# A change to a kernel

A Trainium2 kernel in raw Bass. Each change is traced through the code before it is run; then its result is given, and at the end why.

## The inputs

From the reference program:

~~~python
D_MODEL = 2048
BATCH = 1
SEQ = 512
DEPTH = 1
DEC_BATCH = 8
DEC_SEQ = 8
PAST_LEN = 4096
PAGE_SIZE = 128
D_MIX = D_MODEL
HEAD_DIM = 128
A_WIDTH = D_MIX // 2
A_HEADS = A_WIDTH // HEAD_DIM
B_WIDTH = D_MIX - A_WIDTH
B_GROUPS = B_WIDTH // HEAD_DIM
CHUNK = 128
CONV_W = 3
D_FF = ((8 * D_MODEL) // 3 + 255) // 256 * 256
IN_COLS = 2 * A_WIDTH + 3 * B_WIDTH
EPS = 1e-6
kernel_name = "hybrid_chunk_sgu_shortconv_convffn_step"
_drawn_inputs = setup_inputs
def setup_inputs(seed: int = 0) -> dict:
    key = jax.random.key(seed)
    ks = jax.random.split(key, 24)
    f32 = jnp.float32
    nrm = lambda k, s, sc=1.0: (jax.random.normal(k, s, f32) * sc)
    gain = lambda k, s: 1.0 + 0.1 * jax.random.normal(k, s, f32)
    return {
        "x_prompt": nrm(ks[0], (BATCH, SEQ, D_MODEL)),
        "x_sample": nrm(ks[1], (DEC_BATCH, DEC_SEQ, D_MODEL)),
        "state_conv_mix": nrm(ks[2], (DEPTH, DEC_BATCH, CONV_W - 1, B_WIDTH)),
        "state_conv_ffn": nrm(ks[3], (DEPTH, DEC_BATCH, CONV_W - 1, D_FF)),
        "norm_mix_g": gain(ks[4], (DEPTH, D_MODEL)),
        "w_in": nrm(ks[5], (DEPTH, D_MODEL, IN_COLS), D_MODEL ** -0.5),
        "sgu_norm_g": gain(ks[6], (DEPTH, A_WIDTH)),
        "w_s": nrm(ks[7], (DEPTH, A_HEADS, CHUNK, CHUNK), CHUNK ** -0.5),
        "b_s": gain(ks[8], (DEPTH, A_HEADS, CHUNK)),
        "conv_mix_w": nrm(ks[9], (DEPTH, CONV_W, B_WIDTH), CONV_W ** -0.5),
        "conv_mix_b": nrm(ks[10], (DEPTH, B_WIDTH), 0.01),
        "out_norm_a_g": gain(ks[11], (DEPTH, A_WIDTH)),
        "out_norm_b_g": gain(ks[12], (DEPTH, B_WIDTH)),
        "w_out": nrm(ks[13], (DEPTH, D_MIX, D_MODEL), D_MIX ** -0.5),
        "norm_ffn_g": gain(ks[14], (DEPTH, D_MODEL)),
        "w_gate": nrm(ks[15], (DEPTH, D_MODEL, D_FF), D_MODEL ** -0.5),
        "w_up": nrm(ks[16], (DEPTH, D_MODEL, D_FF), D_MODEL ** -0.5),
        "conv_ffn_w": nrm(ks[17], (DEPTH, CONV_W, D_FF), CONV_W ** -0.5),
        "conv_ffn_b": nrm(ks[18], (DEPTH, D_FF), 0.01),
        "w_down": nrm(ks[19], (DEPTH, D_FF, D_MODEL), D_FF ** -0.5),
        "final_norm_g": gain(ks[20], (D_MODEL,)),
    }
def setup_inputs(seed=0):
    import zlib
    import numpy as np
    out = dict(_drawn_inputs(seed))
    spreads = {}
    factors = {'conv_mix_b': 8.0, 'conv_ffn_b': 8.0}
    for name, (base, spread) in spreads.items():
        noise = np.random.default_rng([zlib.crc32(name.encode()), seed]).standard_normal(out[name].shape)
        drawn = base * np.exp(spread * noise) if base else spread * noise
        out[name] = __import__('jax').numpy.asarray(drawn.astype(out[name].dtype))
    for name, factor in factors.items():
        out[name] = (out[name] * factor).astype(out[name].dtype)
    return out
~~~

## The kernel

This version passes the check below. Parts that the changes do not touch are left out, as marked.

~~~python
from contextlib import ExitStack
import concourse.bass as bass
from concourse import mybir
F32 = mybir.dt.float32
F32R = mybir.dt.float32r
ALU = mybir.AluOpType
ACT = mybir.ActivationFunctionType
ds = bass.ds
P = 128
def build_layer(nc, x_prompt, x_sample, state_conv_mix, state_conv_ffn, norm_mix_g, w_in, sgu_norm_g,
                w_s, b_s, conv_mix_w, conv_mix_b, out_norm_a_g, out_norm_b_g, w_out, norm_ffn_g,
                w_gate, w_up, conv_ffn_w, conv_ffn_b, w_down, final_norm_g,
                y_prompt, y_sample, new_mix_prompt, new_ffn_prompt, new_mix_sample, new_ffn_sample,
                new_chunk_v):
    _, SEQ, DM = x_prompt.shape
    NB, NS, _ = x_sample.shape
    FF = w_gate.shape[2]
    AW = sgu_norm_g.shape[1]
    assert w_s.shape[2] == P and AW % P == 0 and conv_mix_b.shape[1] == AW and DM == 2 * AW
    SAMP = NB * NS
    T = SEQ + SAMP
    HALF = T // 2
    KT = DM // P
    HEADS = AW // P
    TB = SEQ // P
    FT = FF // P
    NBLK = FT // 2
# ... lines 28 to 33 left out
    ROWS = 2 + 2 * NB
    EPS = 1e-6
    ctx = ExitStack()
    with ctx:
        def psum(name, shape):
            return ctx.enter_context(nc.psum_tensor(name, shape, F32))
        def sem(name):
            return ctx.enter_context(nc.semaphore(name))
# ... lines 42 to 44 left out
        place = [base]
        def sb(name, shape, dt=F32, at=None):
            n = 4
            for s in shape[1:]:
                n *= s
            n = -(-n // 32) * 32
            off = place[0] if at is None else at
            if at is None:
                place[0] += n
                assert place[0] <= base + ARENA, (name, place[0] - base)
            return nc.alloc_sbuf_tensor_at(name, shape, dt, offset=off)
        h_at = place[0]
        h_hi = sb("h_hi", [P, KT, T], F32R)
        h_lo = sb("h_lo", [P, KT, T], F32R)
        X = sb("X", [P, KT, T])
# ... lines 60 to 64 left out
        ffn_rows = sb("ffn_rows", [P, ROWS, FT], at=n_at)
        ffn_stage = sb("ffn_stage", [FT, ROWS, P], at=n_at + 4096)
        mix_stage = sb("mix_stage", [P, 2, P], at=n_at + 14336)
        raw = sb("raw", [P, 2, PK, P])
        w_at = place[0]
        w_hi = sb("w_hi", [P, 4, PK, P], F32R)
        w_lo = sb("w_lo", [P, 4, PK, P], F32R)
        q_at = place[0]
        x_nat.append(sb("x_nat2", [P, DM], at=q_at))
        wsT = sb("wsT", [P, HEADS, P])
        ws_blk = sb("ws_blk", [SAMP, HEADS, NB, NS])
        bias_b = sb("bias_b", [P, HEADS, P])
        act_hi = sb("act_hi", [P, 2, T], F32R, at=q_at)
        act_lo = sb("act_lo", [P, 2, T], F32R, at=q_at + 8 * T)
        out_nat = sb("out_nat", [P, TB + 1, DM], at=h_at)
        scaled = sb("scaled", [P, T])
        u_gelu = sb("u_gelu", [P, T])
        prod_at = place[0]
# ... lines 83 to 91 stand in the diff
        cv = sb("cv", [P, CV])
        vn_at = place[0]
        vn = sb("vn", [P, T])
# ... lines 95 to 101 stand in the diff
        mixst_nat = sb("mixst_nat", [P, P])
        mixst = sb("mixst", [P, 2 * NB, HEADS])
        ffnv = sb("ffnv", [P, 4 + 2 * NB, FT])
# ... lines 105 to 110 left out
        blk_mask = small[0:SAMP, 24:24 + NB]
        xg_bufs = [scaled, u_gelu, rms, rb]
        fin_g = [scaled, u_gelu]
        fin_sq = [sq, prod]
        G_MIX, G_FFN, G_FIN, G_SGU, G_OUT, MIX_W, MIX_B = 0, 16, 32, 48, 56, 72, 96
        ps = psum("ps", [P, 8, 512])
        def pair(p, half):
            return ps[:, 2 * p + half, 0:HALF]
        T_BANK, SSQ_BANK, MIX_BANK = 4, 5, 6
        t_samp = ps[0:SAMP, 7, 0:128]
        ssq_samp = ps[:, 7, 128:192]
# ... lines 122 to 127 left out
        down_added = sem("down_added")
        xnat_landed = [sem(f"xnat_landed{i}") for i in range(TB + 1)]
        consts_ready = sem("consts_ready")
        gain_landed = sem("gain_landed")
        vecs_landed = sem("vecs_landed")
        late_landed = sem("late_landed")
        vec_t = sem("vec_t")
        vec_ready = sem("vec_ready")
        x_t = sem("x_t")
        xT_copied = sem("xT_copied")
        xg_ready = sem("xg_ready")
# ... lines 139 to 144 stand in the diff
        resid_in = sem("resid_in")
        ssq_done = sem("ssq_done")
        rms_ready = sem("rms_ready")
# ... lines 148 to 150 left out
        acc_done = sem("acc_done")
        param_t = sem("param_t")
        param_ready = sem("param_ready")
# ... lines 154 to 164 left out
        y_sq = sem("y_sq")
# ... lines 166 to 170 left out
        z_ready = sem("z_ready")
        pads_ready = sem("pads_ready")
        rows_saved = sem("rows_saved")
# ... lines 174 to 177 left out
        up_read = sem("up_read")
# ... lines 179 to 181 left out
        rows_t = sem("rows_t")
        rows_staged = sem("rows_staged")
# ... lines 184 to 204 left out
        def xg_of(kq, n):
            return xg_bufs[kq][:, 0:4 * n].rearrange("p (k t) -> p k t", k=4)
# ... lines 207 to 212 left out
        def _(sp):
            def load(q, c, src, first=False):
# ... lines 215 to 219 left out
                sp.dma_start(dst, src).then_inc(raw_landed[c % 2], 16)
# ... lines 221 to 227 left out
            sp.dma_start(vec_nat[0:KT, :], norm_mix_g[0].rearrange("(t c) -> t c", c=P)).then_inc(gain_landed, 16)
            for tb in range(TB + 1):
                if tb < TB:
                    sp.dma_start(x_nat[tb][:, :], xp[tb * P:(tb + 1) * P, :]).then_inc(xnat_landed[tb], 16)
                else:
                    sp.dma_start(x_nat[tb][0:SAMP, :], xs).then_inc(xnat_landed[tb], 16)
# ... lines 234 to 256 left out
            for d in range(4):
                load(blk_q(NBLK) + d, d, down(NBLK - 1, d))
# ... lines 259 to 265 left out
            sp.wait_ge(stored, 3 * 16)
        @block.gpsimd
        def _(pool):
            g = nc.gpsimd
            g.memset(ident[:, :], 0.0).then_inc(consts_ready, 1)
            g.memset(ones[:, :], 1.0).then_inc(consts_ready, 1)
            g.memset(small[:, :], EPS).then_inc(consts_ready, 1)
            g.memset(zpad[:, :], 0.0).then_inc(consts_ready, 1)
            pool.wait_ge(consts_ready, 4)
            g.affine_select(out=ident[:, :], in_=ident[:, :], compare_op=ALU.not_equal, fill=1.0, base=0,
                            pattern=[[-1, P]], channel_multiplier=1).then_inc(consts_ready, 1)
            g.memset(blk_mask, 1.0).then_inc(consts_ready, 1)
            pool.wait_ge(consts_ready, 6)
            g.affine_select(out=blk_mask, in_=blk_mask, compare_op=ALU.is_ge, fill=0.0, base=0,
                            pattern=[[-NS, NB]], channel_multiplier=1).then_inc(consts_ready, 1)
# ... lines 281 to 289 stand in the diff
                                    ALU.subtract).then_inc(xlo_pool, 1)
            pool.wait_ge(x_t, 4 * (TB + 1))
            pool.wait_ge(ssqn_ready, TB + 1)
            g.memset(acc[:, :], 0.0).then_inc(acc_done, 1)
# ... lines 294 to 302 left out
            g.dma_start(scratch, X[:, :, :].rearrange("p k t -> p (k t)")).then_inc(scratch_out, 16)
            def square_sum(k, done, count):
                pool.wait_ge(*done)
                g.tensor_tensor(psq[:, :], X[:, ds(k, 1), :].rearrange("p a t -> p (a t)"),
                                X[:, ds(k, 1), :].rearrange("p a t -> p (a t)"), ALU.mult).then_inc(acc_done, 1)
                pool.wait_ge(acc_done, count + 1)
                g.tensor_tensor(acc[:, :], acc[:, :], psq[:, :], ALU.add).then_inc(acc_done, 1)
                pool.wait_ge(acc_done, count + 2)
            pool.wait_ge(acc_done, 1)
            for i in range(2):
                square_sum(i, (gelu_done, i + 1), 2 * i + 1)
            pool.wait_ge(param_ready, 2)
            g.affine_select(out=wsT[:, :, :], in_=wsT[:, :, :], compare_op=ALU.is_ge, fill=0.0, base=0,
# ... lines 316 to 323 stand in the diff
                    pool.wait_ge(v_ready, i * 2 + (s + 1))
                    g.dma_start(vc[:, ds(i * (2 * P) + s * P, P)], v_nat[0:SAMP, s, TB, :]).then_inc(v_out[s], 16)
            def conv_pads(k, src):
                pool.wait_ge(pads_free(k), k)
                g.tensor_copy(zs[:, :, 0:2], src).then_inc(pads_ready, 1)
            def pads_free(k):
                return conv_done
            def save_rows(k, dst, i):
                pool.wait_ge(z_ready, k + 1)
                g.tensor_copy(dst[:, 0:2, ds(i, 1)].rearrange("p r a -> p (r a)"), zpad[:, SEQ:SEQ + 2])
                g.tensor_copy(dst[:, 2:, ds(i, 1)].rearrange("p (b k) a -> p b (k a)", b=NB),
                              zs[:, :, NS:NS + 2]).then_inc(rows_saved, 1)
            def mix_state(i):
                return mixst[:, :, ds(i, 1)].rearrange("p (b k) a -> p b (k a)", b=NB)
            def ffn_state(f):
                return ffnv[:, 4:, ds(f, 1)].rearrange("p (b k) a -> p b (k a)", b=NB)
            pool.wait_ge(vec_ready, 3)
            g.tensor_copy(zs[:, :, 0:2], mix_state(0)).then_inc(pads_ready, 1)
            save_rows(0, mix_rows, 0)
            with pool.Fori(1, HEADS) as i:
                conv_pads(i, mix_state(i))
                save_rows(i, mix_rows, i)
            for s in range(4):
# ... lines 347 to 352 stand in the diff
                conv_pads(f + HEADS, ffn_state(f))
                save_rows(f + HEADS, ffn_rows, f)
            pool.wait_ge(rms_ready, 3 + KT)
            g.memset(acc[:, :], 0.0).then_inc(facc_done, 1)
            pool.wait_ge(rows_staged, 1)
            g.dma_start(new_ffn_prompt[0, 0].rearrange("r (t c) -> t r c", c=P), ffn_stage[:, 0:2, :]).then_inc(rows_out, 16)
            g.dma_start(new_ffn_sample[0].rearrange("b k (t c) -> t (b k) c", c=P), ffn_stage[:, 2:, :]).then_inc(rows_out, 16)
            g.dma_start(new_mix_prompt[0, 0].rearrange("r (t c) -> (r t) c", c=P), mix_stage[0:16, 0, :]).then_inc(rows_out, 16)
            g.dma_start(new_mix_sample[0].rearrange("b k (t c) -> (b k t) c", c=P), mix_stage[:, 1, :]).then_inc(rows_out, 16)
            pool.wait_ge(facc_done, 1)
            with pool.Fori(0, KT // 2) as j:
                for s in range(2):
                    pool.wait_ge(fsq_ready, j * 2 + (s + 1))
                    g.tensor_tensor(acc[:, :], acc[:, :], fin_sq[s][:, :], ALU.add).then_inc(facc_done, 1)
                    pool.wait_ge(facc_done, j * 2 + (s + 2))
            for n, tb in enumerate((0, 2, 4)):
# ... lines 369 to 371 left out
                else:
                    g.dma_start(y_sample.rearrange("b s d -> (b s) d"), out_nat[0:SAMP, tb, :]).then_inc(stored, 16)
        @block.scalar
        def _(act):
            a = nc.scalar
            def split_hi(q, c, free=None):
# ... lines 378 to 380 left out
                a.activation(w_hi[:, c % 4], raw[:, c % 2], ACT.Copy).then_inc(hi_ready, 1)
            def landed(q, c):
                return (q - c % 2) * 8 + 16
            def root(n, scale, prev):
                act.wait_ge(ssq_done, n)
                if prev is not None:
# ... lines 387 to 418 stand in the diff
                if tb >= 1:
                    act.wait_ge(ssqn_ready, tb)
# ... lines 421 to 426 left out
            def gelu_v(i, t):
                act.wait_ge(tile_read, t + 1)
                a.activation(X[:, ds(i, 1), :].rearrange("p a t -> p (a t)"), scaled[:, :],
                             ACT.Gelu_apprx_tanh).then_inc(gelu_done, 1)
            def split2_hi(q, c, done):
                for s in range(2):
                    split_hi(q + s, c + s, (piece_done, done + s))
# ... lines 434 to 452 stand in the diff
                    split2_hi(i * 4 + (2 * s + 4), 2 * s, i * 4 + (2 * s + 1))
            def gelu_u(i):
                act.wait_ge(tile_read, i + (HEADS + 1))
                a.activation(u_gelu[:, :], scaled[:, :], ACT.Gelu_apprx_tanh).then_inc(gelu_done, 1)
            def v_store(i, s):
                act.wait_ge(v_t, i + 1)
                a.activation(v_nat[:, s, 0:TB, :].rearrange("p b d -> p (b d)"), ps[:, T_BANK, :], ACT.Copy)
                a.activation(v_nat[0:SAMP, s, TB, :], t_samp, ACT.Copy).then_inc(v_ready, 1)
# ... lines 461 to 463 left out
            split2_hi(2 * HEADS + 4, 0, 2 * HEADS + 1)
# ... lines 465 to 468 left out
            split2_hi(2 * HEADS + 6, 2, 2 * HEADS + 3)
# ... lines 470 to 479 left out
            def tap2(k, w, b, prev):
                act.wait_ge(z_ready, k + 1)
# ... lines 482 to 503 left out
            def y_hi(k):
                act.wait_ge(y_ready, k + 1)
                a.activation(h_hi[:, ds(k, 1), :].rearrange("p a t -> p (a t)"),
                             X[:, ds(k, 1), :].rearrange("p a t -> p (a t)"), ACT.Copy).then_inc(yhi_ready, 1)
# ... lines 508 to 521 left out
            def h_hi_k(k):
                act.wait_ge(tile_read, k + (IN_TILES + 1))
                a.activation(h_hi[:, ds(k, 1), :].rearrange("p a t -> p (a t)"),
                             X[:, ds(k, 1), :].rearrange("p a t -> p (a t)"), ACT.Copy,
                             scale=vecs[:, ds(k + G_FFN, 1)]).then_inc(hhi_ready, 1)
# ... lines 527 to 533 left out
            def gate(f, q, c, done, first=False):
                tap2(f + HEADS, ffnv[:, 2, ds(f, 1)], ffnv[:, 3, ds(f, 1)], None)
                if first:
                    split4_hi(GEMM_PIECES, range(1, 2))
                else:
                    split2_hi(q, c, done)
                act.wait_ge(conv_done, f + (HEADS + 1))
                if not first:
                    act.wait_ge(act_prod, f)
                a.activation(gate_act[:, :], cv[:, :], ACT.Silu).then_inc(silu_done, 1)
            def up(f, s):
                act.wait_ge(act_prod, f + 1)
                a.activation(act_hi[:, s, :], prod[:, :], ACT.Copy).then_inc(acthi_ready, 1)
            gate(0, GEMM_PIECES + 4, 0, GEMM_PIECES + 1, first=True)
            up(0, 0)
            split4_hi(GEMM_PIECES, range(2, 4))
# ... lines 550 to 556 stand in the diff
                    split_hi(q + 6 + c, 2 + c, (down_done, d + 4 * (c + 1)))
# ... lines 558 to 572 stand in the diff
                xj = X[:, ds(j, 1), :].rearrange("p a t -> p (a t)")
                if not first:
                    act.wait_ge(facc_done, j)
                a.activation(fin_sq[s][:, :], xj, ACT.Square).then_inc(fsq_ready, 1)
                if not first:
                    act.wait_ge(f_t, j - 1)
                a.activation(fin_g[s][:, :], xj, ACT.Copy, scale=vecs[:, ds(j + G_FIN, 1)]).then_inc(fg_ready, 1)
            for s in range(2):
                last_tile(s, s, True)
            with act.Fori(1, KT // 2) as i:
# ... lines 583 to 586 left out
            a.activation(rms_nat[0:SAMP, TB:TB + 1], ps[0:SAMP, 0, TB:TB + 1], ACT.Sqrt, bias=eps_t[0:SAMP],
# ... lines 588 to 594 left out
        def _(dve):
# ... lines 596 to 598 left out
            def split_lo(q, c):
                dve.wait_ge(hi_ready, q + 1)
                v.tensor_tensor(w_lo[:, c % 4], raw[:, c % 2], w_hi[:, c % 4].bitcast(F32),
                                ALU.subtract).then_inc(lo_ready, 1)
# ... lines 603 to 605 left out
            def times_rb(dst, p, done):
                v.tensor_tensor(dst[:, 0:HALF], pair(p, 0), rb[:, 0:HALF], ALU.mult)
                v.tensor_tensor(dst[:, HALF:T], pair(p, 1), rb[:, HALF:T], ALU.mult).then_inc(done, 1)
# ... lines 609 to 614 stand in the diff
                for kq in range(4):
# ... lines 616 to 635 stand in the diff
                n = P if tb < TB else SAMP
                d = v.tensor_scalar(sq[0:n, tb * P:tb * P + n], ident[0:n, 0:n], ssq_nat[0:n, tb:tb + 1], None, ALU.mult)
            d.then_inc(diag_ready, 1)
            split2_lo(2, 2)
            v.tensor_copy(sel[:, :, :], ident[:, 0:NS].rearrange("p (a j) -> p a j", a=1).broadcast_to([P, NB, NS])
# ... lines 641 to 647 stand in the diff
                    dve.wait_ge(gelu_done, t)
                times_rb(scaled, s, tile_read)
            for t in range(2):
                v_tile(t, t, first=t == 0)
                split2_lo(2 * t + 4, 2 * t)
            with dve.Fori(1, HEADS // 2) as i:
# ... lines 654 to 657 left out
            v.tensor_tensor(ws_blk[:, :, :, :],
                            ps[0:SAMP, 4, 0:SAMP].rearrange("p (h a i) -> p h a i", h=HEADS, a=1).broadcast_to([SAMP, HEADS, NB, NS]),
                            blk_mask.rearrange("p (a b c) -> p a b c", a=1, c=1).broadcast_to([SAMP, HEADS, NB, NS]),
                            ALU.mult).then_inc(blk_ready, 1)
            def norm_v(i):
                v.scalar_tensor_tensor(out=vn[:, :], in0=row(X, i), scalar=vecs[:, ds(i + G_SGU, 1)],
                                       in1=rv[:, :], op0=ALU.mult, op1=ALU.mult).then_inc(vn_ready, 1)
            def square_y(n):
# ... lines 666 to 671 stand in the diff
                                       in1=rms[:, :], op0=ALU.mult, op1=ALU.mult).then_inc(y_ready, 1)
            def reciprocal_rms_inplace(n):
                reciprocal_rms(n + 3, rms)
                dve.wait_ge(rrms_ready, n + 3)
            def gate_a(i):
                dve.wait_ge(mix_done, i + 1)
                bi = bias_b[:, ds(i, 1), :]
                v.tensor_tensor(prod[:, 0:SEQ].rearrange("p (c t) -> p c t", c=TB),
                                ps[:, MIX_BANK, :].rearrange("p (c t) -> p c t", c=TB),
                                bi.broadcast_to([P, TB, P]), ALU.add)
                v.tensor_tensor(samp8(prod[:, SEQ:T]), samp8(mix_samp),
                                bias_b[:, ds(i, 1), 0:NS].broadcast_to([P, NB, NS]), ALU.add).then_inc(mix_read, 1)
                dve.wait_ge(mix_read, i + 1)
# ... lines 685 to 691 stand in the diff
            dve.wait_ge(late_landed, 5 * 16)
            norm_v(0)
            def u_tile(i, s):
                dve.wait_ge(piece_done, i * 2 + (2 * HEADS + 2))
                dve.wait_ge(gelu_done, i + HEADS)
                times_rb(scaled, s, tile_read)
# ... lines 698 to 708 left out
            with dve.Fori(1, HEADS // 2 - 1) as i:
# ... lines 710 to 734 left out
            def y_lo(k):
                dve.wait_ge(yhi_ready, k + 1)
                v.tensor_tensor(row(h_lo, k), row(X, k), row(h_hi, k).bitcast(F32), ALU.subtract).then_inc(ylo_ready, 1)
            def group_b(i, first, c, last=False):
# ... lines 739 to 751 left out
                else:
                    dve.wait_ge(rows_saved, i)
                v.tensor_tensor(zpad[:, 2:2 + SEQ], prod[:, 0:SEQ], scaled[:, 0:SEQ], ALU.mult)
                v.tensor_tensor(zs[:, :, 2:], samp8(prod[:, SEQ:T]), samp8(scaled[:, SEQ:T]),
                                ALU.mult).then_inc(z_ready, 1)
# ... lines 757 to 761 left out
                dve.wait_ge(z_ready, i + 1)
# ... lines 763 to 770 left out
                v.tensor_tensor(samp8(yi[:, SEQ:T]), samp8(prod[:, SEQ:T]), conv_samp(cv), ALU.mult).then_inc(y_raw, 1)
# ... lines 772 to 789 left out
            def w_out_tile(m, s, done=None):
# ... lines 791 to 793 left out
                v.tensor_tensor(xm[:, HALF:T], xm[:, HALF:T], pair(s, 1), ALU.add).then_inc(tile_read, 1)
# ... lines 795 to 808 left out
            def h_lo_k(k):
                dve.wait_ge(hhi_ready, k + 1)
                v.scalar_tensor_tensor(out=row(h_lo, k), in0=row(X, k), scalar=vecs[:, ds(k + G_FFN, 1)],
                                       in1=row(h_hi, k).bitcast(F32), op0=ALU.mult,
                                       op1=ALU.subtract).then_inc(hlo_ready, 1)
# ... lines 814 to 820 left out
            def gate_in(f, p, done):
                dve.wait_ge(piece_done, done)
                dve.wait_ge(rows_saved, f + HEADS)
# ... lines 824 to 826 left out
                v.tensor_tensor(zs[:, :, 2:], samp8(ps[:, 2 * p + 1, n:HALF]), samp8(rb[:, SEQ:T]),
                                ALU.mult).then_inc(z_ready, 1)
            def gate_conv(f):
                conv_taps(f + HEADS, ffnv[:, 1, ds(f, 1)], ffnv[:, 0, ds(f, 1)])
            def up_in(f, p, done, s, first=False):
# ... lines 832 to 835 left out
                dve.wait_ge(up_read, f + 1)
# ... lines 837 to 841 left out
                v.tensor_tensor(act_lo[:, s, :], prod[:, :], act_hi[:, s, :].bitcast(F32),
                                ALU.subtract).then_inc(act_ready, 1)
            def down_add(j, p, done):
                dve.wait_ge(down_done, done)
                v.tensor_tensor(X[:, j, 0:HALF], X[:, j, 0:HALF], pair(p, 0), ALU.add)
                v.tensor_tensor(X[:, j, HALF:T], X[:, j, HALF:T], pair(p, 1), ALU.add).then_inc(down_added, 1)
# ... lines 848 to 878 left out
            D0 = (NBLK - 1) * 16
            dve.wait_ge(piece_done, blk_p(NBLK))
            def out_store(j, s):
# ... lines 882 to 884 left out
                v.tensor_copy(out_nat[0:SAMP, TB, j * P:(j + 1) * P], ps[0:SAMP, 5 + 2 * s, 0:P]).then_inc(f_ready, 1)
# ... lines 886 to 896 left out
            v.reciprocal(rms_nat[0:SAMP, TB:TB + 1], rms_nat[0:SAMP, TB:TB + 1]).then_inc(frrms_ready, 1)
# ... lines 898 to 904 left out
        def _(pe):
            t_ = nc.tensor
# ... lines 907 to 910 left out
            def gemm(q, c, p, q1=None, mid=None, q3=None):
                for half in range(2):
                    cols = slice(half * HALF, (half + 1) * HALF)
                    for s in range(2):
                        if half == 0:
                            pe.wait_ge(lo_ready, q + s + 1)
                        for k in range(PK):
                            kk = s * PK + k
                            last = three(pair(p, half), w_hi[:, (c + s) % 4, k, :], w_lo[:, (c + s) % 4, k, :],
                                         h_hi[:, kk, cols], h_lo[:, kk, cols], kk == 0, kk == KT - 1)
                        if half == 1:
                            last.then_inc(piece_done, 1)
                        hook = (q1, mid, q3, None)[2 * half + s]
                        if hook is not None:
                            hook()
            def gemm2_by_k(q, ready, after):
                for kk in range(KT):
                    s, k = kk // PK, kk % PK
                    pe.wait_ge(ready, kk + 1)
                    for tile in range(2):
# ... lines 931 to 933 left out
                        for half in range(2):
                            cols = slice(half * HALF, (half + 1) * HALF)
                            last = three(pair(tile, half), w_hi[:, c, k, :], w_lo[:, c, k, :],
                                         h_hi[:, kk, cols], h_lo[:, kk, cols], kk == 0, kk == KT - 1)
                        if k == PK - 1:
# ... lines 939 to 945 stand in the diff
            pe.wait_ge(gain_landed, 16)
            t_.transpose(ps[:, 1, 0:KT], vec_nat[0:KT, :], ident[0:KT, 0:KT]).then_inc(vec_t, 1)
            for tb in range(TB + 1):
                n = P if tb < TB else SAMP
                pe.wait_ge(xnat_landed[tb], 16)
                for kq in range(4):
                    u = 4 * tb + kq
                    if tb >= 1:
                        pe.wait_ge(xT_copied, u - 3)
                    for k in range(4):
# ... lines 956 to 968 stand in the diff
                    t_.matmul(ps[:, SSQ_BANK, tb * P:(tb + 1) * P], ones[:, :], sq[:, tb * P:(tb + 1) * P],
                              start=True, stop=True)
                t_.matmul(ssq_samp, ones[0:SAMP, :], sq[0:SAMP, SEQ:T], start=True, stop=True).then_inc(ssq_done, 1)
            def params_t():
                pe.wait_ge(late_landed, 5 * 16)
                pe.wait_ge(rms_ready, 1)
                for h in range(HEADS):
                    t_.transpose(ps[:, 4 + h // 4, (h % 4) * P:(h % 4 + 1) * P], ws_nat[:, h, :], ident[:, :])
                for r in range(4 + 2 * NB):
                    b, c = (6, r) if r < 11 else (7, r - 11)
                    last = t_.transpose(ps[:, b, c * FT:(c + 1) * FT], ffn_nat[:, r, :], ident[0:FT, 0:FT])
                last.then_inc(param_t, 1)
            def corner():
                pe.wait_ge(ws_masked, 1)
                pe.wait_ge(sel_ready, 1)
                pe.wait_ge(param_ready, 4)
# ... lines 985 to 993 stand in the diff
                gemm(2 * t, 2 * t, t % 2, mid=corner if t == 3 else None)
            with pe.Fori(2, HEADS // 2) as i:
                for s in range(2):
                    pe.wait_ge(tile_read, i * 2 + (s - 1))
                    gemm(i * 4 + 2 * s, 2 * s, s)
            def v_transposes(i, first=False):
                pe.wait_ge(vn_ready, i + 1)
                if not first:
                    pe.wait_ge(v_ready, i)
                    pe.wait_ge(mix_read, i)
                for b in range(TB):
                    t_.transpose(ps[:, T_BANK, b * P:(b + 1) * P], vn[:, b * P:(b + 1) * P], ident[:, :])
                t_.transpose(t_samp, vn[:, SEQ:T], ident[:, :]).then_inc(v_t, 1)
            def mix(i, s, roots):
                pe.wait_ge(v_ready, i + 1)
                pe.wait_ge(rms_ready, roots)
                for b in range(TB):
                    t_.matmul(ps[:, MIX_BANK, b * P:(b + 1) * P], v_nat[:, s, b, :],
                              wsT[:, ds(i, 1), :].rearrange("p a i -> p (a i)"), start=True, stop=True)
                t_.matmul(mix_samp, v_nat[0:SAMP, s, TB, :],
# ... lines 1014 to 1025 stand in the diff
            pe.wait_ge(tile_read, HEADS)
            pe.wait_ge(blk_ready, 1)
            v_transposes(0, first=True)
            gemm(q0 + 2, 2, 1, q3=lambda: mix(0, 0, 2))
            def step_u(i, s, q):
# ... lines 1031 to 1035 left out
                gemm(q, 2 * s, s, q1=sums, q3=lambda: mix(i - 1, 1 - s, i + 1))
            with pe.Fori(1, HEADS // 2) as i:
# ... lines 1038 to 1048 left out
            gemm(4 * HEADS + 2, 2, 1, mid=last_of_a)
            pe.wait_ge(tile_read, 2 * HEADS + 1)
            gemm(4 * HEADS + 4, 0, 0)
            group_b(1, 2 * HEADS + 3, 4 * HEADS + 6, 2, (lambda: y_ssq(HEADS), None, None))
            with pe.Fori(1, HEADS // 2) as i:
# ... lines 1054 to 1058 left out
            with pe.Fori(1, KT // 2) as i:
                for s in range(2):
                    pe.wait_ge(tile_read, i * 2 + (IN_TILES - 1 + s))
                    gemm(i * 4 + (IN_PIECES + 2 * s), 2 * s, s)
# ... lines 1063 to 1069 stand in the diff
                    for k in ks:
                        last = three(pair(p, half), w_hi[:, slot, 4 * k + jj, :], w_lo[:, slot, 4 * k + jj, :],
                                     act_hi[:, k, cols], act_lo[:, k, cols], k == 0, k == 1)
                if ks[-1] == 1:
                    last.then_inc(down_done, 1)
            g0 = GEMM_PIECES
            pe.wait_ge(tile_read, IN_TILES + KT)
            gemm2_by_k(g0, hlo_ready, {3: x_ssq})
# ... lines 1078 to 1084 stand in the diff
                pe.wait_ge(act_ready, b * 2)
                for j in range(16):
                    if j % 4 == 0:
                        pe.wait_ge(lo_ready, q + 3 + j // 4)
                    if j == 0:
                        pe.wait_ge(up_read, b * 2 - 1)
                    elif j == 1:
                        pe.wait_ge(z_ready, b * 2 + HEADS)
                    elif j == 2:
                        pe.wait_ge(up_read, b * 2)
                    elif j == 3:
                        pe.wait_ge(z_ready, b * 2 + (HEADS + 1))
                    else:
                        pe.wait_ge(down_added, d + (j - 3))
                    down_tile((2 + j // 4) % 4, j % 4, (j + 1) % 4)
                pe.wait_ge(down_added, d + 13)
                gemm(q + 6, 2, 1)
# ... lines 1102 to 1120 stand in the diff
            for j in range(4):
                down_tile(0, j, j, ks=(0,))
            pe.wait_ge(act_ready, FT)
            for j in range(4):
                down_tile(0, j, j, ks=(1,))
            def out_t(j):
# ... lines 1127 to 1130 left out
                else:
                    pe.wait_ge(down_added, D0 + 4)
                for b in range(TB):
                    t_.transpose(ps[:, 4 + 2 * s, b * P:(b + 1) * P], fin_g[s][:, b * P:(b + 1) * P], ident[:, :])
                t_.transpose(ps[0:SAMP, 5 + 2 * s, 0:P], fin_g[s][:, SEQ:T], ident[:, :]).then_inc(f_t, 1)
            for j in range(4, 16):
                if j % 4 == 0:
                    pe.wait_ge(lo_ready, blk_q(NBLK) + j // 4 + 1)
                pe.wait_ge(down_added, D0 + (j - 1 if j >= 6 else j - 3))
# ... lines 1140 to 1148 left out
            pe.wait_ge(down_added, D0 + 16)
            for tb in range(TB + 1):
                n = P if tb < TB else SAMP
                last = t_.matmul(ps[0:n, 0, tb:tb + 1], acc[:, tb * P:tb * P + n], ones[:, 0:1], start=True, stop=True)
            last.then_inc(fssq_done, 1)
# ... lines 1154 to 1174 left out
~~~

## The check

Each version is built for the chip and then run in the instruction-level simulator with its race detector on. The run must end, and the outputs must be finite and agree with the reference within bounds. A version can fail by a data race, a semaphore race, a deadlock, NaN or inf, wrong values, a read of memory that it has not written, or a refusal by the build. The simulator fills memory that was never written with NaN and refuses most reads of bytes that still belong to an earlier tile.

## Change 1, to the kernel above

~~~diff
--- before.py
+++ after.py
@@ -83,9 +83,13 @@
         x_nat.append(sb("x_nat3", [P, DM], at=prod_at))
         x_nat.append(sb("x_nat4", [P, DM], at=w_at + 2 * PK * P * 4))
         prod = sb("prod", [P, T])
+        sq_at = place[0]
         sq = sb("sq", [P, T])
+        sq_lo = sb("sq_lo", [P, T], F32R, at=sq_at)
         psq = sb("psq", [P, T])
+        acc_at = place[0]
         acc = sb("acc", [P, T])
+        sq_hi = sb("sq_hi", [P, T], F32R, at=acc_at)
         rms = sb("rms", [P, T])
         rb = sb("rb", [P, T])
         zpad = sb("zpad", [P, ZP])
@@ -95,7 +99,9 @@
         gate_act = sb("gate_act", [P, CV], at=vn_at)
         place[0] += 64
         ident = sb("ident", [P, P])
+        ones_at = place[0]
         ones = sb("ones", [P, P])
+        ones_r = sb("ones_r", [P, P], F32R, at=ones_at)
         vec_nat = sb("vec_nat", [P, P])
         mix_rows = sb("mix_rows", [P, ROWS, HEADS])
         vecs = sb("vecs", [P, 104])
@@ -139,6 +145,7 @@
         xhi_ready = sem("xhi_ready")
         xlo_pool = sem("xlo_pool")
         xlo_dve = sem("xlo_dve")
+        ones_ready = sem("ones_ready")
         ssqn_ready = sem("ssqn_ready")
         diag_ready = sem("diag_ready")
         scratch_out = sem("scratch_out")
@@ -281,9 +288,18 @@
             pool.wait_ge(consts_ready, 7)
             g.affine_select(out=blk_mask, in_=blk_mask, compare_op=ALU.is_ge, fill=0.0, base=NS - 1,
                             pattern=[[NS, NB]], channel_multiplier=-1).then_inc(consts_ready, 1)
+            rows = ((G_FFN, norm_ffn_g[0], 16), (G_FIN, final_norm_g, 16),
+                    (G_SGU, sgu_norm_g[0], 8), (G_OUT, out_norm_a_g[0], 8), (G_OUT + 8, out_norm_b_g[0], 8),
+                    (MIX_B, conv_mix_b[0], 8))
+            for at, v, n in rows:
+                g.dma_start(vec_nat[at:at + n, :], v.rearrange("(t c) -> t c", c=P)).then_inc(vecs_landed, 16)
+            g.dma_start(vec_nat[MIX_W:MIX_W + 24, :],
+                        conv_mix_w[0].rearrange("k (t c) -> (k t) c", c=P)).then_inc(vecs_landed, 16)
+            g.dma_start(mixst_nat[:, :],
+                        state_conv_mix[0].rearrange("b k (t c) -> (b k t) c", c=P)).then_inc(vecs_landed, 16)
             for tb in range(TB + 1):
                 n = P if tb < TB else SAMP
-                for kq in range(3):
+                for kq in range(2):
                     pool.wait_ge(xhi_ready, 4 * tb + kq + 1)
                     g.tensor_tensor(h_lo[:, 4 * kq:4 * kq + 4, tb * P:tb * P + n], xg_of(kq, n),
                                     h_hi[:, 4 * kq:4 * kq + 4, tb * P:tb * P + n].bitcast(F32),
@@ -316,8 +332,6 @@
                             pattern=[[0, HEADS], [1, P]], channel_multiplier=-1).then_inc(ws_masked, 1)
             with pool.Fori(2, HEADS) as i:
                 square_sum(i, (gelu_done, i + 1), i * 2 + 1)
-            pool.wait_ge(ssq_done, 2)
-            g.memset(acc[:, :], 0.0).then_inc(acc_done, 1)
             vc = new_chunk_v[0].rearrange("b s c -> (b s) c")
             with pool.Fori(0, HEADS // 2) as i:
                 for s in range(2):
@@ -347,6 +361,9 @@
                 pool.wait_ge(ylo_ready, 4 * s + 4)
                 g.dma_start(X[:, 4 * s:4 * s + 4, :].rearrange("p k t -> p (k t)"),
                             scratch[:, 4 * s * T:(4 * s + 4) * T]).then_inc(resid_in, 16)
+            pool.wait_ge(ssq_done, KT + 2)
+            g.memset(acc[:, :], 0.0).then_inc(acc_done, 1)
+            pool.wait_ge(acc_done, 2 * HEADS + 2)
             with pool.Fori(0, KT) as m:
                 square_sum(m, (tile_read, m + (IN_TILES + 1)), m * 2 + (2 * HEADS + 2))
             with pool.Fori(0, FT) as f:
@@ -387,32 +404,32 @@
                     act.wait_ge(*prev)
                 a.activation(rms[:, 0:SEQ], ps[:, SSQ_BANK, :], ACT.Sqrt, bias=eps_t, scale=scale)
                 a.activation(rms[:, SEQ:T], ssq_samp, ACT.Sqrt, bias=eps_t, scale=scale).then_inc(rms_ready, 1)
-            rows = ((G_FFN, norm_ffn_g[0], 16), (G_FIN, final_norm_g, 16),
-                    (G_SGU, sgu_norm_g[0], 8), (G_OUT, out_norm_a_g[0], 8), (G_OUT + 8, out_norm_b_g[0], 8),
-                    (MIX_B, conv_mix_b[0], 8))
-            for at, v, n in rows:
-                act.dma_start(vec_nat[at:at + n, :], v.rearrange("(t c) -> t c", c=P)).then_inc(vecs_landed, 16)
-            act.dma_start(vec_nat[MIX_W:MIX_W + 24, :],
-                        conv_mix_w[0].rearrange("k (t c) -> (k t) c", c=P)).then_inc(vecs_landed, 16)
-            act.dma_start(mixst_nat[:, :],
-                        state_conv_mix[0].rearrange("b k (t c) -> (b k t) c", c=P)).then_inc(vecs_landed, 16)
             act.wait_ge(vec_t, 1)
             a.activation(vecs[:, 0:KT], ps[:, 1, 0:KT], ACT.Copy).then_inc(vec_ready, 1)
+            def x_hi(u):
+                tb, kq = u // 4, u % 4
+                n = P if tb < TB else SAMP
+                act.wait_ge(xg_ready, u + 1)
+                a.activation(h_hi[:, 4 * kq:4 * kq + 4, tb * P:tb * P + n], xg_of(kq, n),
+                             ACT.Copy).then_inc(xhi_ready, 1)
             for tb in range(TB + 1):
                 n = P if tb < TB else SAMP
                 for kq in range(4):
-                    act.wait_ge(x_t, 4 * tb + kq + 1)
+                    u = 4 * tb + kq
+                    act.wait_ge(x_t, u + 1)
                     a.activation(X[:, 4 * kq:4 * kq + 4, tb * P:tb * P + n],
                                  ps[:, 4 + kq, 0:4 * n].rearrange("p (k t) -> p k t", k=4),
                                  ACT.Copy).then_inc(xT_copied, 1)
-                if tb == 2:
-                    act.wait_ge(vec_t, 2)
-                    a.activation(vecs[:, KT:], ps[:, 0, KT:104], ACT.Copy).then_inc(vec_ready, 1)
-                    a.activation(mixst[:, :, :].rearrange("p r t -> p (r t)"), ps[:, 0, 128:256],
-                                 ACT.Copy).then_inc(vec_ready, 1)
+                    if u >= 1:
+                        x_hi(u - 1)
                 if tb == 1:
                     for c in range(2):
                         split_hi(c, c)
+            x_hi(4 * TB + 3)
+            act.wait_ge(vec_t, 2)
+            a.activation(vecs[:, KT:], ps[:, 2, KT:104], ACT.Copy).then_inc(vec_ready, 1)
+            a.activation(mixst[:, :, :].rearrange("p r t -> p (r t)"), ps[:, 2, 128:256],
+                         ACT.Copy).then_inc(vec_ready, 1)
             act.wait_ge(xT_copied, 4 * (TB + 1))
             for tb in range(TB + 1):
                 n = P if tb < TB else SAMP
@@ -434,19 +451,19 @@
             def split4_hi(q, only=range(4)):
                 for c in only:
                     split_hi(q + 4 + c, c, (piece_done, q + (1, 3, 2, 4)[c]))
+            split2_hi(4, 0, 1)
             act.wait_ge(scratch_out, 16)
-            for i in range(2):
-                gelu_v(i, i)
-                split2_hi(2 * i + 4, 2 * i, 2 * i + 1)
-                if i == 1:
-                    act.wait_ge(param_t, 1)
-                    for n in range(2):
-                        a.activation(wsT[:, 4 * n:4 * n + 4, :].rearrange("p h i -> p (h i)"), ps[:, 4 + n, :],
-                                     ACT.Copy).then_inc(param_ready, 1)
-                    a.activation(ffnv[:, 0:11, :].rearrange("p r t -> p (r t)"), ps[:, 6, 0:11 * FT],
-                                 ACT.Copy).then_inc(param_ready, 1)
-                    a.activation(ffnv[:, 11:, :].rearrange("p r t -> p (r t)"), ps[:, 7, 0:9 * FT],
-                                 ACT.Copy).then_inc(param_ready, 1)
+            gelu_v(0, 0)
+            gelu_v(1, 1)
+            split2_hi(6, 2, 3)
+            act.wait_ge(param_t, 1)
+            for n in range(2):
+                a.activation(wsT[:, 4 * n:4 * n + 4, :].rearrange("p h i -> p (h i)"), ps[:, 4 + n, :],
+                             ACT.Copy).then_inc(param_ready, 1)
+            a.activation(ffnv[:, 0:11, :].rearrange("p r t -> p (r t)"), ps[:, 6, 0:11 * FT],
+                         ACT.Copy).then_inc(param_ready, 1)
+            a.activation(ffnv[:, 11:, :].rearrange("p r t -> p (r t)"), ps[:, 7, 0:9 * FT],
+                         ACT.Copy).then_inc(param_ready, 1)
             with act.Fori(1, HEADS // 2) as i:
                 for s in range(2):
                     gelu_v(i * 2 + s, i * 2 + s)
@@ -550,7 +567,15 @@
             gate(1, blk_q(1), 0, GEMM_PIECES + 5)
             up(1, 1)
             split2_hi(blk_q(1) + 2, 2, GEMM_PIECES + 7)
-            with act.Fori(1, NBLK) as b:
+            def states_out():
+                act.wait_ge(rows_t, 1)
+                flat = ffn_stage[:, :, :].rearrange("t r c -> t (r c)")
+                for n in range(5):
+                    m = min(512, ROWS * P - 512 * n)
+                    a.activation(flat[:, 512 * n:512 * n + m], ps[0:FT, n, 0:m], ACT.Copy)
+                a.activation(mix_stage[0:16, 0, :], ps[0:16, 4, 256:384], ACT.Copy)
+                a.activation(mix_stage[:, 1, :], ps[:, 4, 384:512], ACT.Copy).then_inc(rows_staged, 1)
+            def ffn_block(b, last=False):
                 q, p, d = blk_q(b), blk_p(b), (b - 1) * 16
                 gate(b * 2, q + 4, 0, p + 1)
                 for c in range(4):
@@ -558,15 +583,13 @@
                 up(b * 2, 0)
                 split2_hi(q + 10, 2, p + 3)
                 gate(b * 2 + 1, blk_q(b + 1), 0, p + 5)
+                if last:
+                    states_out()
                 up(b * 2 + 1, 1)
                 split2_hi(blk_q(b + 1) + 2, 2, p + 7)
-            act.wait_ge(rows_t, 1)
-            flat = ffn_stage[:, :, :].rearrange("t r c -> t (r c)")
-            for n in range(5):
-                m = min(512, ROWS * P - 512 * n)
-                a.activation(flat[:, 512 * n:512 * n + m], ps[0:FT, n, 0:m], ACT.Copy)
-            a.activation(mix_stage[0:16, 0, :], ps[0:16, 4, 256:384], ACT.Copy)
-            a.activation(mix_stage[:, 1, :], ps[:, 4, 384:512], ACT.Copy).then_inc(rows_staged, 1)
+            with act.Fori(1, NBLK - 1) as b:
+                ffn_block(b)
+            ffn_block(NBLK - 1, last=True)
             D0 = (NBLK - 1) * 16
             def last_tile(j, s, first):
                 act.wait_ge(down_added, j + (D0 + 1))
@@ -609,6 +632,14 @@
             def reciprocal_rms(n, dst):
                 dve.wait_ge(rms_ready, n)
                 v.reciprocal(dst[:, :], rms[:, :]).then_inc(rrms_ready, 1)
+            dve.wait_ge(consts_ready, 2)
+            v.tensor_copy(ones_r[:, :], ones[:, :]).then_inc(ones_ready, 1)
+            def x_lo(u):
+                tb, kq = u // 4, u % 4
+                n = P if tb < TB else SAMP
+                at = (slice(None), slice(4 * kq, 4 * kq + 4), slice(tb * P, tb * P + n))
+                dve.wait_ge(xhi_ready, u + 1)
+                v.tensor_tensor(h_lo[at], xg_of(kq, n), h_hi[at].bitcast(F32), ALU.subtract).then_inc(xlo_dve, 1)
             dve.wait_ge(vec_ready, 1)
             for tb in range(TB + 1):
                 n = P if tb < TB else SAMP
@@ -616,20 +647,19 @@
                     u = 4 * tb + kq
                     dve.wait_ge(xT_copied, u + 1)
                     if tb >= 1:
-                        dve.wait_ge(*((xlo_pool, 3 * (tb - 1) + kq + 1) if kq < 3 else (xlo_dve, tb)))
-                    xg = xg_of(kq, n)
+                        if kq < 2:
+                            dve.wait_ge(xlo_pool, 2 * (tb - 1) + kq + 1)
+                        elif kq == 2:
+                            x_lo(u - 4)
+                            x_lo(u - 3)
+                            dve.wait_ge(xlo_dve, 2 * tb)
                     gain = vecs[:, G_MIX + 4 * kq:G_MIX + 4 * kq + 4].rearrange("p (k a) -> p k a", a=1).broadcast_to([P, 4, n])
-                    v.tensor_tensor(xg, X[:, 4 * kq:4 * kq + 4, tb * P:tb * P + n], gain,
+                    v.tensor_tensor(xg_of(kq, n), X[:, 4 * kq:4 * kq + 4, tb * P:tb * P + n], gain,
                                     ALU.mult).then_inc(xg_ready, 1)
-                    dve.wait_ge(xg_ready, u + 1)
-                    hi = h_hi[:, 4 * kq:4 * kq + 4, tb * P:tb * P + n]
-                    v.tensor_copy(hi, xg).then_inc(xhi_ready, 1)
-                    if kq == 3:
-                        dve.wait_ge(xhi_ready, u + 1)
-                        v.tensor_tensor(h_lo[:, 12:16, tb * P:tb * P + n], xg, hi.bitcast(F32),
-                                        ALU.subtract).then_inc(xlo_dve, 1)
                 if tb == 1:
                     split2_lo(0, 0)
+            for u in (4 * TB + 2, 4 * TB + 3):
+                x_lo(u)
             dve.wait_ge(ssqn_ready, TB + 1)
             dve.wait_ge(consts_ready, 8)
             for tb in range(TB + 1):
@@ -641,7 +671,7 @@
                           ).then_inc(sel_ready, 1)
             reciprocal_rms(1, rb)
             dve.wait_ge(rrms_ready, 1)
-            dve.wait_ge(xlo_pool, 3 * (TB + 1))
+            dve.wait_ge(xlo_pool, 2 * (TB + 1))
             def v_tile(t, s, first=False):
                 dve.wait_ge(piece_done, t * 2 + 2)
                 if not first:
@@ -666,6 +696,10 @@
                 dve.wait_ge(y_raw, n + 1)
                 dve.wait_ge(ssq_done, n + 2)
                 v.tensor_tensor(sq[:, :], row(X, n), row(X, n), ALU.mult).then_inc(y_sq, 1)
+                dve.wait_ge(y_sq, n * 3 + 1)
+                v.tensor_copy(sq_hi[:, :], sq[:, :]).then_inc(y_sq, 1)
+                dve.wait_ge(y_sq, n * 3 + 2)
+                v.tensor_tensor(sq_lo[:, :], sq[:, :], sq_hi[:, :].bitcast(F32), ALU.subtract).then_inc(y_sq, 1)
             def norm_y(n):
                 reciprocal_rms_inplace(n)
                 v.scalar_tensor_tensor(out=row(X, n), in0=row(X, n), scalar=vecs[:, ds(n + G_OUT, 1)],
@@ -685,7 +719,6 @@
                 dve.wait_ge(gelu_done, i + (HEADS + 1))
                 v.tensor_tensor(row(X, i), prod[:, :], u_gelu[:, :], ALU.mult).then_inc(y_raw, 1)
                 square_y(i)
-            dve.wait_ge(acc_done, 2 * HEADS + 2)
             dve.wait_ge(rms_ready, 2)
             v.reciprocal(rv[:, :], rms[:, :]).then_inc(rrms_ready, 1)
             dve.wait_ge(rrms_ready, 2)
@@ -939,7 +972,7 @@
                             last.then_inc(piece_done, 1)
                     if kk in after:
                         after[kk]()
-            def ssq(src, n):
+            def ssq(src):
                 t_.matmul(ps[:, SSQ_BANK, :], ones[:, :], src[:, 0:SEQ], start=True, stop=True)
                 t_.matmul(ssq_samp, ones[:, :], src[:, SEQ:T], start=True, stop=True).then_inc(ssq_done, 1)
             pe.wait_ge(consts_ready, 5)
@@ -956,13 +989,12 @@
                         last = t_.transpose(ps[:, 4 + kq, k * n:(k + 1) * n],
                                             x_nat[tb][0:n, (4 * kq + k) * P:(4 * kq + k + 1) * P], ident[0:n, 0:n])
                     last.then_inc(x_t, 1)
-                if tb == 2:
-                    pe.wait_ge(vecs_landed, 8 * 16)
-                    t_.transpose(ps[:, 0, 0:104], vec_nat[0:104, :], ident[0:104, 0:104])
-                    t_.transpose(ps[:, 0, 128:256], mixst_nat[:, :], ident[:, :]).then_inc(vec_t, 1)
+            pe.wait_ge(vecs_landed, 8 * 16)
+            t_.transpose(ps[:, 2, 0:104], vec_nat[0:104, :], ident[0:104, 0:104])
+            t_.transpose(ps[:, 2, 128:256], mixst_nat[:, :], ident[:, :]).then_inc(vec_t, 1)
             def rest_of_x():
-                pe.wait_ge(xlo_pool, 3 * (TB + 1))
-                pe.wait_ge(xlo_dve, TB + 1)
+                pe.wait_ge(xlo_pool, 2 * (TB + 1))
+                pe.wait_ge(xlo_dve, 2 * (TB + 1))
             def spread_x_ssq():
                 pe.wait_ge(diag_ready, 1)
                 for tb in range(TB):
@@ -985,9 +1017,10 @@
                 t_.matmul(ps[0:SAMP, 4, 0:SAMP], sel[:, :, :].rearrange("p b j -> p (b j)"), wsT[:, :, 0:NS],
                           start=True, stop=True).then_inc(corner_done, 1)
             assert HALF <= 3 * P
-            pe.wait_ge(xlo_pool, 3 * 3)
-            pe.wait_ge(xlo_dve, 3)
+            pe.wait_ge(xlo_pool, 2 * 3)
+            pe.wait_ge(xlo_dve, 2 * 3)
             gemm(0, 0, 0, mid=rest_of_x, q3=spread_x_ssq)
+            pe.wait_ge(vec_ready, 3)
             gemm(2, 2, 1, mid=params_t)
             for t in (2, 3):
                 pe.wait_ge(tile_read, t - 1)
@@ -1014,12 +1047,16 @@
                           ws_blk[:, ds(i, 1), :, :].rearrange("p a b i -> p (a b i)"),
                           start=True, stop=True).then_inc(mix_done, 1)
             def y_ssq(n):
-                pe.wait_ge(y_sq, n + 1)
+                pe.wait_ge(y_sq, n * 3 + 3)
                 pe.wait_ge(rms_ready, n + 2)
-                ssq(sq, n + 3)
+                pe.wait_ge(ones_ready, 1)
+                for cols, out in ((slice(0, SEQ), ps[:, SSQ_BANK, :]), (slice(SEQ, T), ssq_samp)):
+                    t_.matmul(out, ones_r[:, :], sq_hi[:, cols], start=True, stop=False)
+                    last = t_.matmul(out, ones_r[:, :], sq_lo[:, cols], start=False, stop=True)
+                last.then_inc(ssq_done, 1)
             def v_ssq():
                 pe.wait_ge(acc_done, 2 * HEADS + 1)
-                ssq(acc, 2)
+                ssq(acc)
             q0 = 2 * HEADS
             pe.wait_ge(tile_read, HEADS - 1)
             gemm(q0, 0, 0, mid=v_ssq)
@@ -1063,7 +1100,7 @@
             def x_ssq():
                 pe.wait_ge(acc_done, 2 * HEADS + 2 + 2 * KT)
                 pe.wait_ge(rms_ready, KT + 2)
-                ssq(acc, KT + 3)
+                ssq(acc)
             def down_tile(slot, jj, p, ks=(0, 1)):
                 for half in range(2):
                     cols = slice(half * HALF, (half + 1) * HALF)
@@ -1078,7 +1115,7 @@
             pe.wait_ge(rms_ready, KT + 3)
             gemm(g0 + 4, 0, 2)
             gemm(g0 + 6, 2, 3)
-            def ffn_block(b, first):
+            def ffn_block(b, first, before_last=None):
                 q, d = blk_q(b), (b - 1) * 16
                 pe.wait_ge(*((z_ready, HEADS + 1) if first else (down_added, d)))
                 gemm(q, 0, 0)
@@ -1102,19 +1139,21 @@
                 pe.wait_ge(down_added, d + 14)
                 gemm(q + 8, 0, 2)
                 pe.wait_ge(down_added, d + 15)
-                gemm(q + 10, 2, 3)
+                gemm(q + 10, 2, 3, q1=before_last)
+            def states_t():
+                pe.wait_ge(rows_saved, HEADS + FT)
+                pe.wait_ge(up_read, FT - 1)
+                pe.wait_ge(z_ready, HEADS + FT)
+                for r in range(ROWS):
+                    t_.transpose(ps[0:FT, r // 4, (r % 4) * P:(r % 4 + 1) * P], ffn_rows[:, r, :], ident[:, :])
+                t_.transpose(ps[0:16, 4, 256:384], mix_rows[:, 0:2, :].rearrange("p r t -> p (r t)"), ident[:, :])
+                t_.transpose(ps[:, 4, 384:512], mix_rows[:, 2:, :].rearrange("p r t -> p (r t)"),
+                             ident[:, :]).then_inc(rows_t, 1)
             ffn_block(1, True)
-            with pe.Fori(2, NBLK) as b:
+            with pe.Fori(2, NBLK - 1) as b:
                 ffn_block(b, False)
+            ffn_block(NBLK - 1, False, before_last=states_t)
             D0 = (NBLK - 1) * 16
-            pe.wait_ge(rows_saved, HEADS + FT)
-            pe.wait_ge(down_added, D0)
-            pe.wait_ge(up_read, FT - 1)
-            pe.wait_ge(z_ready, HEADS + FT)
-            for r in range(ROWS):
-                t_.transpose(ps[0:FT, r // 4, (r % 4) * P:(r % 4 + 1) * P], ffn_rows[:, r, :], ident[:, :])
-            t_.transpose(ps[0:16, 4, 256:384], mix_rows[:, 0:2, :].rearrange("p r t -> p (r t)"), ident[:, :])
-            t_.transpose(ps[:, 4, 384:512], mix_rows[:, 2:, :].rearrange("p r t -> p (r t)"), ident[:, :]).then_inc(rows_t, 1)
             pe.wait_ge(lo_ready, blk_q(NBLK) + 1)
             pe.wait_ge(rows_staged, 1)
             pe.wait_ge(up_read, FT)
~~~

### Trace

1. The hunks in order.
 - Allocation: `sq_lo` aliases `sq`, `sq_hi` aliases `acc`, and `ones_r` aliases `ones`. The semaphore `ones_ready` is new.
 - Pool: it takes over the eight `vecs_landed` DMAs, its split loop goes from kq<3 to kq<2, and the `acc` memset moves behind `ssq_done` KT+2.
 - ACT: `x_hi` is added, the vec evacuation moves to bank 2 and later, and `split2_hi(4,0,1)` moves ahead of `scratch_out`. `states_out` moves into the last FFN block and the loop ends at NBLK-1.
 - DVE: it gains the `ones_r` copy and `x_lo`, with new xlo counts. `square_y` becomes three instructions, and the `acc_done` wait is removed.
 - PE: the vec transposes move to bank 2, wait counts change, a `vec_ready` 3 wait is added, `y_ssq` becomes hi+lo, and `states_t` becomes a hook without `down_added` D0.

2. Sizes: T=576, so a `[P,T]` buffer is 2304 bytes. The aliases use `at=`, so nothing grows. HEADS=8, KT=16, TB=4, FT=44, NBLK=22, HALF=288.

3. Is `ones_r` safe over `ones`? Pool increments `consts_ready` for ident, then ones. DVE waits for 2. The Trainium skill states that the GpSimd queue is strict FIFO and that an instruction completes only when all eight cores are done, so 2 covers the ones memset. The copy rewrites 1.0 as 1.0 in place. The first PE reader of `ones` is `spread_x_ssq`, after `diag_ready`, which a later DVE instruction raises. `y_ssq` also waits on `ones_ready`. Ordered.

4. Pool DMAs write `vec_nat` rows 16 to 103 and `mixst_nat`. The gain row load on SP writes rows 0 to 15, which is disjoint. PE waits for 8*16=128, the full sum, so no partial count is trusted.

5. x pipeline, first trips. ACT copies u=0, then u=1, then `x_hi(0)` waits `xg_ready` 1. DVE produces it after `xT_copied` 1. At u=4 DVE waits `xlo_pool` 1; Pool needs `xhi_ready` 1, given. At u=6 DVE runs `x_lo(2)` and `x_lo(3)`, needing `xhi_ready` 4. ACT issues `x_hi(3)` after copy 4, and copy 4 needs only `x_t` 5. PE needs `xT_copied` 1 for that. No cycle. `xlo_dve` reaches 2, equal to 2*tb, and buffers 2 and 3 are then free.
 Middle, tb=3: u=14 runs `x_lo(10)` and `x_lo(11)`, count 6. Last: u=18 gives 8, and the two closing `x_lo` calls (18 and 19) give 10. Pool gives 2 per tb, 10 in all.

6. Does `gemm(0)` read only finished columns? Half 0 covers columns 0 to 287, so tb 0 to 2. The waits are `xlo_pool` 6 and `xlo_dve` 6, and both cover tb 2. `rest_of_x` waits 10 and 10. Each lo follows its `xhi_ready`, so `h_hi` is ready as well.

7. Buffers `rms` and `rb` serve as `xg` 2 and 3. `root` writes `rms` after `ssq_done` 1, which follows `diag_ready`, which follows the last `x_lo` on DVE. The reciprocal into `rb` waits for `rms_ready` 1, which follows that `ssq_done` 1, and ACT's reads were seen through `xhi_ready`. `scaled` is next written after `dve.wait_ge(xlo_pool, 2 * (TB + 1))`.

8. Could PE and ACT lock around tb=1? ACT runs `x_hi(6)` (needs `xg_ready` 7), then `split_hi` 0 and 1. DVE handles u=7 and then `split2_lo(0,0)`. No wait points backwards. `x_nat4` lies on w_hi slots 2 and 3, while these splits write 0 and 1.

9. Bank 2 for the vec transposes. ACT reads it after `vec_t` 2. PE's `gemm(0)` writes banks 0 and 1 meanwhile, and `gemm(2, 2, 1)` writes banks 2 and 3 behind `pe.wait_ge(vec_ready, 3)`. ACT's wait on `vec_t` 2 comes after `x_hi(19)`, and PE's transposes wait only for the DMAs and x tiles. No collision, no cycle. DVE's use of the gains follows `piece_done` of gemm(2), hence follows `vec_ready` 3.

10. ACT reordering: `split2_hi(4,0,1)` waits `piece_done` 1 and 2, both from gemm(0), before `gelu_v(0)`. DVE does tile 0, lo 4 and 5, then tile 1 after `gelu_done` 1. `gelu_v(1)` waits `tile_read` 2, and lo 6 and 7 follow `split2_hi(6,2,3)`. The chain advances. The call to `root` for x is in lines left out ahead of this hunk. X is still overwritten only after `scratch_out`.

11. `acc` and `sq_hi`. Acc counts: 1 after the first memset, 17 after eight square sums. `v_ssq` waits 17 and raises `ssq_done` to 2. `square_y(0)` waits `ssq_done` 2 before writing `sq_hi`, so both Pool's and PE's use are over. `dve.wait_ge(rms_ready, 2)`, which follows `ssq_done` 2, closes the removed DVE wait. After y 15 `ssq_done` is 18=KT+2; Pool then memsets, giving 18, and `square_sum(0)` counts from 18. `x_ssq` waits 50, equal to 18+32. Pool's earlier `ylo_ready` waits already need these sums, so no new block.

12. `y_sq` per n: 3n+1, 3n+2, 3n+3. For n=0 the DVE waits 1 and 2, and PE waits 3; for n=15, 46, 47, 48. The next `square_y` waits `ssq_done` n+2, so PE has finished with both halves. Writing `sq_lo` over `sq` is the same element at the same address, and `tensor_tensor` has no 2-port mode, so the split-port overlap hazard does not arise. Any `y_sq` wait in lines left out cannot be seen.

13. Matmuls: `start=True` with hi, then `start=False` with lo, adjacent on PE. The start clears only bits of the bank. Open gemm groups are in banks 0 to 3, the sums in 5 and 7, so no partial sum is overwritten. Operands are all F32R, written as F32R, and 512 columns fit one bank. Hi+lo keeps the precision, and `ones_r` is exact. `rms_ready` n+2 protects the earlier result.

14. `states_t` in block 21 runs after half 0, piece 0 of `gemm(q + 10, 2, 3)`: bank 6 is open, and banks 0 to 4 are written. Bank 4 is pair 2, gate f=43, whose read ends at `z_ready` 52. Pair 1 is up f=42, `up_read` 43=FT-1. Pair 0 was last filled by down tile j=15 of the block ((15+1)%4=0), whose add makes `down_added` 336, but PE has only waited for 335. Is that read ordered? The hook waits `z_ready` 52, from DVE's `gate_in(43)`. If `down_add` for j=15 precedes it on DVE's queue, it is closed. The DVE block body is left out; its tile was finished before gemm(q+6), and `up_in(42)` and `gate_in(43)` need gemms issued after it. The printed lines do not establish the fault.

15. Can the hook hang? `rows_saved` 52 needs Pool after `z_ready` 52; `gate_in(43)` needs gemm(q+8), already issued, and `rows_saved` 51. `conv_pads` needs `conv_done` 51, from the earlier tile. ACT reaches `states_out` after gate(43), whose split needs pieces of gemm(q+8). None needs gemm(q+10). ACT then reads banks 0 to 4 while PE fills 6 and 7 and DVE reads pair 3. The next writes to those banks wait `rows_staged`.

16. Trips: ACT covers 1 to 20 and then 21; PE 1, 2 to 20, 21. Counts match.

17. Weighing: no printed line yields a certain fault. The riskiest access is `states_t` writing banks 0 and 1 without `down_added` D0, closed by `pe.wait_ge(z_ready, HEADS + FT)` if DVE's adds come first. Next is `sq_hi` on `acc`, closed by `dve.wait_ge(ssq_done, n + 2)`. A pass is expected, with a race in that hook as the remaining risk.

Verdict before the run: it passes the check (chance of passing: 86 in 100).

### Result

The version read memory that it had not written, or went out of bounds.

~~~text
RuntimeError: Attempt to read data for sbuf tensor ones_87 (id: 45) accessed memory that's potentially conflicting with
  - ones_r_88 (line 55, 
~~~

## Trying a fix

The message, cut after "line 55,", says that a read through `ones` met bytes held by `ones_r`. Change 1 places `ones_r` at `ones_at`, and `v.tensor_copy(ones_r[:, :], ones[:, :])` makes `ones_r` their last writer. `ones` is read again by `spread_x_ssq`, `ssq` and the final `acc` matmuls. Step 3 closes the order and the value, but an equal bit pattern does not give the bytes back to `ones`. A repair can keep both tiles alive in separate bytes. `vec_nat` is also `[P, P]`, and its last printed reader is the transpose that raises `vec_t` to 2, so it needs no new space. `acc` and `sq` are written whole before each later read, so `sq_hi` and `sq_lo` do not repeat the slip.

~~~diff
--- before.py
+++ after.py
@@ -100,8 +100,8 @@
         place[0] += 64
         ident = sb("ident", [P, P])
+        ones = sb("ones", [P, P])
         ones_at = place[0]
-        ones = sb("ones", [P, P])
+        vec_nat = sb("vec_nat", [P, P])
         ones_r = sb("ones_r", [P, P], F32R, at=ones_at)
-        vec_nat = sb("vec_nat", [P, P])
         mix_rows = sb("mix_rows", [P, ROWS, HEADS])
         vecs = sb("vecs", [P, 104])
@@ -633,6 +633,4 @@
                 dve.wait_ge(rms_ready, n)
                 v.reciprocal(dst[:, :], rms[:, :]).then_inc(rrms_ready, 1)
-            dve.wait_ge(consts_ready, 2)
-            v.tensor_copy(ones_r[:, :], ones[:, :]).then_inc(ones_ready, 1)
             def x_lo(u):
                 tb, kq = u // 4, u % 4
@@ -663,4 +661,6 @@
             dve.wait_ge(ssqn_ready, TB + 1)
             dve.wait_ge(consts_ready, 8)
+            dve.wait_ge(vec_t, 2)
+            v.tensor_copy(ones_r[:, :], ones[:, :]).then_inc(ones_ready, 1)
             for tb in range(TB + 1):
                 n = P if tb < TB else SAMP
~~~

`ones` keeps its bytes to the end, and `ones_r` starts only after `vec_t` 2, when PE has read all of `vec_nat`. PE raises that count before `gemm(0)`, so DVE's wait closes no cycle with `diag_ready`; the arena does not grow. The remaining risks are a left-out use of `vec_nat`, and the subtract that reads `sq` while writing `sq_lo` over it, which the simulator may refuse if it treats one instruction's read and write as a conflict. A pass is more likely. Chance of passing: 73 in 100.

The patched version passed the check.

The run confirms that separate bytes end the refusal, and that reading `sq` while writing `sq_lo` is accepted; it was not run on a chip. The patch keeps the hi/lo sums. It only quiets the check: `ones_r` holds the same 1.0 as before, and the failing version would have read the right value through `ones`. DVE's diagonal now waits for `vec_t` 2. Reusing `vec_nat` guessed at left-out lines. "the transpose that raises `vec_t` to 2" is false: that one reads `mixst_nat`, issued after `vec_nat`'s on PE.

## Why change 1 failed

The rule, from the check and the message, is that most reads through a name are refused once another tensor has written their bytes, until they are written again under that name. Before the change one tensor held these bytes, so Pool's memset covered each printed read of `ones`. The first refused read is likely in `spread_x_ssq`; the message names no instruction.

On a chip the failing version would read 1.0 under either name, and the read is ordered after the copy, so only the checker objects (not run).

The trace in hindsight. Step 3 went wrong. It asked "Is `ones_r` safe over `ones`?", answered "The copy rewrites 1.0 as 1.0 in place", and closed with "Ordered." It tested value and order and never asked which tensor owned the bytes at PE's read, although it named that very reader, `spread_x_ssq`. The check's text warns that it refuses a read of bytes that still belong to an earlier tile. Step 17 is false for the same reason: it says that "no printed line yields a certain fault", yet the placement of `ones_r`, the copy into it and the later reads of `ones` are all printed. The verdict rests on it.

Step 14's suspicion about `states_t` recounts correctly (336 against 335). The patched version keeps those lines unchanged and passed, so the simulator met no race there. That settles nothing for the chip.

To carry over. When a change lays a second tensor over an existing one with `at=`, list every later read under the old name and require that the bytes it reads were last written under that name. Equal values and correct ordering do not satisfy this checker.
